# A change to a kernel

A Trainium2 kernel in raw Bass. Each change is traced through the code before it is run; then its result is given, and at the end why.

## The inputs

From the reference program:

~~~python
D_MODEL = 1024
BATCH = 1
SEQ = 512
DEPTH = 2
N_A_LAYERS = DEPTH // 2
N_B_LAYERS = DEPTH - N_A_LAYERS
N_HEADS = 8
A_HEAD_DIM = 64
A_QK_WIDTH = N_HEADS * 2 * A_HEAD_DIM
A_V_WIDTH = N_HEADS * 2 * A_HEAD_DIM
B_GROUPS = ((128, 1), (512, 4), (2048, 16))
B_NUM_GROUPS = len(B_GROUPS)
B_HEAD_DIM = 64
B_QK_WIDTH = B_NUM_GROUPS * N_HEADS * B_HEAD_DIM
B_OUT_WIDTH = N_HEADS * B_HEAD_DIM
Q_BLOCK = 128
REL_BUCKETS = 32
REL_MAX_EXACT = 16
REL_MAX_DIST = 2048
MOE_GROUPS = 4
MOE_EXPERTS_PER_GROUP = 8
MOE_EXPERTS = MOE_GROUPS * MOE_EXPERTS_PER_GROUP
MOE_TOP_K = 2
MOE_HIDDEN = 512
MOE_BLOCK = 128
EPS = 1e-6
kernel_name = 'hybrid_yoco_diffattn_dilated_hmoe'
_drawn_inputs = setup_inputs
def setup_inputs(seed: int = 0) -> dict:
    key = jax.random.key(seed)
    ks = jax.random.split(key, 28)
    D = D_MODEL
    def nrm(k, shape, scale):
        return jax.random.normal(k, shape, jnp.float32) * scale
    def gain(k, shape):
        return 1.0 + 0.02 * jax.random.normal(k, shape, jnp.float32)
    return {
        'x': nrm(ks[0], (BATCH, SEQ, D), 1.0),
        'c': nrm(ks[1], (BATCH, D), 1.0),
        'rel_bias': nrm(ks[2], (REL_BUCKETS, N_HEADS), 0.5),
        'ada_w': nrm(ks[3], (DEPTH, D, 6 * D), 0.02),
        'ada_b': nrm(ks[4], (DEPTH, 6 * D), 0.02),
        'norm_attn': gain(ks[5], (DEPTH, D)),
        'norm_ffn': gain(ks[6], (DEPTH, D)),
        'a_w_qkv': nrm(ks[7], (N_A_LAYERS, D, 2 * A_QK_WIDTH + A_V_WIDTH), D ** -0.5),
        'a_q_norm': gain(ks[8], (N_A_LAYERS, A_HEAD_DIM)),
        'a_k_norm': gain(ks[9], (N_A_LAYERS, A_HEAD_DIM)),
        'a_lambda': nrm(ks[10], (N_A_LAYERS, 4, A_HEAD_DIM), 0.1),
        'a_subln': gain(ks[11], (N_A_LAYERS, 2 * A_HEAD_DIM)),
        'a_w_o': nrm(ks[12], (N_A_LAYERS, A_V_WIDTH, D), A_V_WIDTH ** -0.5),
        'kv_norm': gain(ks[13], (D,)),
        'kv_ada_w': nrm(ks[14], (D, 2 * D), 0.02),
        'kv_ada_b': nrm(ks[15], (2 * D,), 0.02),
        'kv_w': nrm(ks[16], (D, 2 * B_QK_WIDTH), D ** -0.5),
        'kv_k_norm': gain(ks[17], (B_NUM_GROUPS, B_HEAD_DIM)),
        'b_w_q': nrm(ks[18], (N_B_LAYERS, D, B_QK_WIDTH), D ** -0.5),
        'b_q_norm': gain(ks[19], (N_B_LAYERS, B_NUM_GROUPS, B_HEAD_DIM)),
        'b_w_o': nrm(ks[20], (N_B_LAYERS, B_OUT_WIDTH, D), B_OUT_WIDTH ** -0.5),
        'moe_w_group': nrm(ks[21], (DEPTH, D, MOE_GROUPS), D ** -0.5),
        'moe_b_group': nrm(ks[22], (DEPTH, MOE_GROUPS), 0.01),
        'moe_w_expert': nrm(ks[23], (DEPTH, D, MOE_EXPERTS), D ** -0.5),
        'moe_b_expert': nrm(ks[24], (DEPTH, MOE_EXPERTS), 0.01),
        'moe_w_gate': nrm(ks[25], (DEPTH, MOE_EXPERTS, D, MOE_HIDDEN), D ** -0.5),
        'moe_w_up': nrm(ks[26], (DEPTH, MOE_EXPERTS, D, MOE_HIDDEN), D ** -0.5),
        'moe_w_down': nrm(ks[27], (DEPTH, MOE_EXPERTS, MOE_HIDDEN, D), MOE_HIDDEN ** -0.5),
    }
def setup_inputs(seed=0):
    import zlib
    import numpy as np
    out = dict(_drawn_inputs(seed))
    spreads = {}
    factors = {'norm_attn': 7.802,
     'a_q_norm': 8.0,
     'a_k_norm': 6.35,
     'a_subln': 3.907,
     'kv_norm': 8.0,
     'kv_ada_b': 6.49,
     'kv_k_norm': 8.0,
     'b_q_norm': 8.0,
     'moe_b_group': 3.868,
     'moe_b_expert': 5.536}
    for name, (base, spread) in spreads.items():
        noise = np.random.default_rng([zlib.crc32(name.encode()), seed]).standard_normal(out[name].shape)
        drawn = base * np.exp(spread * noise) if base else spread * noise
        out[name] = jnp.asarray(drawn.astype(out[name].dtype))
    for name, factor in factors.items():
        out[name] = (out[name] * factor).astype(out[name].dtype)
    return out
~~~

## The kernel

This version passes the check below. Parts that the changes do not touch are left out, as marked.

~~~python
import math
from contextlib import ExitStack
import numpy as np
import concourse.bass as bass
from concourse import mybir
F32 = mybir.dt.float32
I32 = mybir.dt.int32
ALU = mybir.AluOpType
ACT = mybir.ActivationFunctionType
AX = mybir.AxisListType
ds = bass.ds
P = 128
D = 1024
S = 512
LAYERS = 2
KC = D // P
TC = S // P
H = 8
DH = 64
GROUPS = 3
BUCKETS, MAX_EXACT, MAX_DIST = 32, 16, 2048
NG, PER_G, E, HID = 4, 8, 32, 512
NR = NG + E
EPS = 1e-6
# ... lines 25 to 31 stand in the diff
FALL = FDIST + 2 * P
C_ID, C_TRI, C_ONE = 0, 128, 256
C_IE, C_IG, C_AID, C_IOTA = 384, 416, 420, 428
C_KEY, C_THR, C_NUM, C_MEAN, C_EPS, C_32 = 556, 588, 610, 642, 770, 771
C_KCOL, C_NCOL, C_SEL, C_END = 772, 773, 774, 810
M_BAND, M_SAME, M_FLIP, M_END = 0, 128, 256, 384
V_C, V_NA, V_KN, V_KAB = 0, 8, 24, 32
V_QG, V_KG, V_SUB, V_BQ, V_BK = 48, 49, 50, 51, 54
# ... lines 40 to 62 stand in the diff
MOE_ORDER = moe_order()
MOE_AT = {b: n for n, b in enumerate(MOE_ORDER)}
# ... lines 65 to 89 left out
    for half, c in SEGMENTS[x % 5]:
# ... lines 91 to 93 left out
def block_order():
    mods = [("mod", 0, i) for i in range(N_MOD0)]
    order = mods[0:4] + [("kq", 0, 0), ("v", 0, 0)] + mods[4:7] + [("kq", 0, 1)] + mods[7:12] + [("v", 0, 1), ("kq", 0, 2)]
# ... lines 97 to 112 stand in the diff
PREVIOUS = [max([i for i in range(n) if SLOT[i] == SLOT[n]], default=None) for n in range(len(ORDER))]
def bucket_table():
    dist = np.concatenate([(S - 1) - np.arange(FDIST), 4 * (P - 1 - np.arange(2 * P))])
# ... lines 116 to 151 left out
        self.eng, self.sem, self.base, self.n, self.it, self.per = eng, sem, 0, 0, 0, 0
# ... lines 153 to 157 left out
        self.base, self.n, self.it, self.per = self.base + self.n, 0, it, per
    def leave(self, times):
        assert self.n == self.per, (self.n, self.per)
        self.base, self.n, self.it, self.per = self.base + self.per * times, 0, 0, 0
class Signal:
    def __init__(self, sem, base):
        self.sem, self.base = sem, base
    def __call__(self, value):
        return self.sem, value + self.base
def program(nc, t, const, masks, buckets, out):
    with ExitStack() as ctx:
        def sb(name, shape, dt=F32):
            return ctx.enter_context(nc.sbuf_tensor(name, shape, dt))
        def sem(name):
            return ctx.enter_context(nc.semaphore(name))
# ... lines 173 to 176 left out
        XN = sb("XN", [P, TC * D])
        HT = sb("HT", [P, KC * S])
        T = sb("T", [P, H * S])
        V = sb("V", [P, TC * GROUPS * HALF])
        W = sb("W", [P, 3840])
        C = sb("C", [P, C_END])
# ... lines 183 to 195 left out
        slot_gate, gatec = sb("slot_gate", [P, NB]), sb("gatec", [P, 1])
# ... lines 197 to 199 left out
        tok = sb("tok", [P, NB], I32)
        token = sb("token", [P, NB])
        eid = sb("eid", [P, E], I32)
        psum = ctx.enter_context(nc.psum_tensor("psum", [P, 8 * 512], F32))
        bank = [psum[:, 512 * i:512 * (i + 1)] for i in range(8)]
        tok_ov, dst_ov = (XN[:, OV_ROUNDS * E * i:OV_ROUNDS * E * (i + 1)].bitcast(I32) for i in range(2))
        gate_ov = XN[:, 2 * OV_ROUNDS * E:3 * OV_ROUNDS * E]
        ident, flip = C[:, C_ID:C_ID + P], V[:, 5376:5376 + P]
        tri, ones = C[:, C_TRI:C_TRI + P], C[:, C_ONE:C_ONE + P]
        x3 = X[:, :].rearrange("p (c n) -> p c n", c=TC)
        xn3 = XN[:, :].rearrange("p (c n) -> p c n", c=TC)
# ... lines 211 to 213 left out
        val = [V[:, 0:TC * w].rearrange("p (c n) -> p c n", c=TC) for w in vw]
        T3 = T[:, :].rearrange("p (h s) -> p h s", h=H)
        mods, kvm = (modall[:, 0:48], modall[:, 64:112]), modall[:, 48:64]
# ... lines 217 to 223 stand in the diff
        const_in, x_in, vec_in, bias_in, col_in = sem("const_in"), sem("x_in"), sem("vec_in"), sem("bias_in"), sem("col_in")
        setup_pe, setup_dve, setup_act = sem("setup_pe"), sem("setup_dve"), sem("setup_act")
        fb_out, hank_in = sem("fb_out"), sem("hank_in")
        dve_s, act_s, pool_s = sem("dve_step"), sem("act_step"), sem("pool_step")
        out_done, rw_clear = sem("out_done"), sem("rw_clear")
        counts = dict(
            ss_ready=TC, rms_arg=TC, rms_root=TC, xn_ready=TC, xt_pe=KC, ht_ready=KC,
            proj_pe=UNITS0, proj_free=UNITS0, sq_ready=16, ms_pe=16, q_root=16, qk_pe=0, qk_t=0,
            s_pe=STEPS0, logits=STEPS0, exps=STEPS0, probs=STEPS0, pt_pe=STEPS0, pt=STEPS0,
# ... lines 233 to 243 stand in the diff
        HTQ, HTP = (ring[:, i, :].rearrange("p (k s) -> p k s", k=KC) for i in (3, 4))
        work = ring[:, 4:6, :].rearrange("p a n -> p (a n)")
        N_TILES, N_STEPS = 24, 16
        SQ = [W[:, 2048 + S * i:2048 + S * (i + 1)] for i in range(2)]
        RS = W[:, 3072:3072 + S]
# ... lines 249 to 251 left out
        OU = XN[:, :].rearrange("p (k t n) -> p k t n", k=2, t=4)
# ... lines 253 to 278 left out
        sm = [dict(**{n: Signal(sems[n], l * k) for n, k in counts.items()},
# ... lines 280 to 317 left out
            return s["dn_pe"](2 * p + 2) if kind == "d" else s["gu_pe"](2 * p + 1 + (kind == "u"))
# ... lines 319 to 324 stand in the diff
            if p == NB - 1:
# ... lines 326 to 329 left out
        def _(sp):
            def used(n):
                kind, l, i = ORDER[n]
                s = sm[l]
                if kind == "mod" and i < 4:
                    sp.wait_ge(mod_pe, i + 1)
                elif kind == "mod":
                    sp.wait_ge(mod_sum, i - 3)
# ... lines 338 to 359 left out
            for l in range(LAYERS):
# ... lines 361 to 384 left out
                for i, (p, kind, half) in enumerate(MOE_ORDER):
# ... lines 386 to 388 left out
                    elif kind == "g":
                        if not ranked:
                            sp.wait_ge(*sm[l]["eid_ready"](1))
# ... lines 392 to 415 stand in the diff
                        del expert[r]
                most = sp.value_load(flag[0:1, 0:1], min_val=0, max_val=S)
                with sp.If(most > 0):
                    sp.wait_ge(*sm[l]["dn_pe"](2 * NB))
                    for b in range(OV_ROUNDS):
                        with sp.Fori(0, E) as e:
                            u0 = b * E
                            g, u, d = expert_weights(l, e)
                            sp.wait_ge(*ov[l]["dn_pe"](e + u0))
                            sp.dma_start(slot(0), g).then_inc(ov[l]["w"].sem, 16)
                            sp.dma_start(slot(1), u).then_inc(ov[l]["w"].sem, 16)
                            sp.dma_start(slot(2), d).then_inc(ov[l]["w"].sem, 16)
                    sp.wait_ge(*ov[l]["dn_pe"](OV_ROUNDS * E))
# ... lines 429 to 439 left out
        def _(pool):
# ... lines 441 to 456 left out
            for l in range(LAYERS):
# ... lines 458 to 470 left out
                else:
                    pool.wait_ge(*s["logits"](N_STEPS))
                gate_diag(ga_diag[l], mods[l][:, 16:24])
                pool.dma_start(rw3[:, :, 0:NG], t["moe_w_group"][l].rearrange("(p j) n -> p j n", j=KC)).then_inc(s["rw_in"].sem, 16)
                pool.dma_start(rw3[:, :, NG:NR], t["moe_w_expert"][l].rearrange("(p j) n -> p j n", j=KC)).then_inc(s["rw_in"].sem, 16)
                pool.dma_start(rbias[:, 0:NG], t["moe_b_group"][l:l + 1, :].broadcast_to([P, NG])).then_inc(s["rw_in"].sem, 16)
                pool.dma_start(rbias[:, NG:NR], t["moe_b_expert"][l:l + 1, :].broadcast_to([P, E])).then_inc(s["rw_in"].sem, 16)
                pool.wait_ge(*s["gate_pe"](1))
# ... lines 479 to 481 left out
                pool.wait_ge(*s["y_added"](1))
                pool.memset(V[:, 0:2 * D], 0.0).then_inc(s["g_zero"].sem, 1)
# ... lines 484 to 494 stand in the diff
                    pool.indirect_dma_start(V[:, b * D:(b + 1) * D], None, xn_d[l],
                                            bass.IndirectOffsetOnAxis(ap=rows, axis=0),
                                            bounds_check=last_token, oob_is_err=False).then_inc(signal, 16)
                def scatter(rows, b, signal):
                    pool.indirect_dma_start(ys_d[l], bass.IndirectOffsetOnAxis(ap=rows, axis=0),
                                            HT[:, b * D:(b + 1) * D], None,
                                            bounds_check=last_row, oob_is_err=False).then_inc(signal, 16)
# ... lines 502 to 515 stand in the diff
                    pool.wait_ge(*s["xr_pe"](2 * NB))
                    step(pool.memset(V[:, 0:2 * D], 0.0))
                    clear_rows(o["scat"].sem)
                    pool.wait_ge(*o["scat"](64))
                    pool.wait_ge(*o["tok"](OV_ROUNDS))
                    for b in range(OV_ROUNDS):
                        with pool.Fori(0, E) as e:
                            step.enter(e, 3)
                            u0 = b * E
                            pool.wait_ge(*o["xr_pe"](e * 2 + 2 * u0))
# ... lines 526 to 538 left out
        def _(act):
# ... lines 540 to 562 left out
            for l in range(LAYERS):
                s, o = sm[l], ov[l]
                mod, scl = mods[l], scls[:, l]
# ... lines 566 to 675 left out
                                    s["gate_row"].sem, 1)
                    for h in (6, 7):
                        head_out(h)
                else:
# ... lines 680 to 719 left out
                    def step_out(x):
                        hp, i = divmod(x, 4)
                        act.wait_ge(*s["o_pe"](x + 1))
                        to = OU[:, i // 2, hp, :]
# ... lines 724 to 753 left out
                            s["gate_row"].sem, 1)
# ... lines 755 to 783 left out
                act.activation(small2[:, 20:36], small2[:, 20:36], ACT.Exp).then_inc(s["route_e_done"].sem, 1)
                act.wait_ge(*s["route_e"](2))
                act.activation(small2[:, 36:40], small2[:, 36:40], ACT.Exp).then_inc(s["route_e_done"].sem, 1)
                act.wait_ge(*s["gate_pe"](2))
                for i in range(2):
                    act.activation(gf_row[:, HALF * i:HALF * (i + 1)], bank[5 + i], ACT.Identity).then_inc(s["gate_row"].sem, 1)
                if l == 0:
                    act.wait_ge(t1_pe, 1)
                    for i in range(2):
                        act.activation(T3[:, 4 * i:4 * i + 4, 0:P],
                                       bank[3 + i].rearrange("p (h n) -> p h n", h=4), ACT.Identity).then_inc(t1_copy, 1)
                def rows_t(e, b):
                    for r in range(2 if e else 1):
                        act.wait_ge(*s["xr_pe"](e * 2 + (r + 1)))
                        if r == 0 and e >= 2:
                            act.wait_ge(*s["gu_pe"](e * 2 - 2))
# ... lines 800 to 806 stand in the diff
                    act.wait_ge(*s["gu_pe"](e * 2 + 1))
                    if e:
                        act.wait_ge(*s["hid_pe"](e))
# ... lines 810 to 818 stand in the diff
                        rows_t(p + 2, p % 2)
                act.wait_ge(*s["flag_ready"](1))
                most = act.value_load(flag[0:1, 0:1], min_val=0, max_val=S)
                with act.If(most > 0):
                    for bb in range(OV_ROUNDS):
                        with act.Fori(0, E) as e:
                            u0 = bb * E
                            for r in range(2):
                                act.wait_ge(*o["xr_pe"](e * 2 + (2 * u0 + r + 1)))
# ... lines 828 to 832 left out
                                ins.then_inc(o["xr_t"].sem, 1)
                            act.wait_ge(*o["gu_pe"](e * 2 + (2 * u0 + 1)))
                            act.activation(four(HIDDEN), by_fours(bank[2]), ACT.Silu).then_inc(o["silu"].sem, 1)
        @block.vector
        def _(dve):
# ... lines 838 to 862 left out
            for l in range(LAYERS):
                s, o = sm[l], ov[l]
                mod, scl = mods[l], scls[:, l]
# ... lines 866 to 868 left out
                def normalised(root, ready, c, eights=False):
                    dve.wait_ge(*root(c + 1))
                    step(dve.reciprocal(small[:, 12 + c:13 + c], small[:, 8 + c:9 + c]))
                    to, x = xn3[:, c, :], x3[:, c, :]
                    if eights:
                        to, x = to.rearrange("p (j q) -> p j q", j=KC), x.rearrange("p (q j) -> p j q", j=KC)
# ... lines 875 to 894 left out
                def half_columns(u):
                    dve.wait_ge(half_red, u + 1)
                    for i in HALVES_AT[u]:
                        at = 4 * N_MOD0 + 2 * i
                        if 4 <= i < 12:
                            rows, at, of = ffn_half(i)
# ... lines 901 to 904 left out
                def mod_columns(i):
# ... lines 906 to 908 left out
                    if 6 <= i < 10:
                        rows, at, of = ffn_block(i)
# ... lines 911 to 1014 left out
                else:
# ... lines 1016 to 1033 left out
                    def tile_norm(n):
# ... lines 1035 to 1039 left out
                        to, a, b = kq_tile(n), bank[n % 2], RS
                        if g:
                            to, a, b = by_residue(to), a.rearrange("p (n r) -> p n r", r=4), b.rearrange("p (n r) -> p n r", r=4)
# ... lines 1043 to 1110 left out
                    dve.tensor_tensor(x3[:, c, cols], x3[:, c, cols], W[:, 0:HALF], ALU.add).then_inc(s["y_added"].sem, 1)
# ... lines 1112 to 1118 left out
                                      ALU.mult, ALU.add).then_inc(s["ht2_v"].sem, 1)
                dve.wait_ge(*s["route_pe"](2))
                dve.tensor_copy(LT[64:P, 256:512], bank[1][64:P, 0:256]).then_inc(s["ht2_v"].sem, 1)
                dve.wait_ge(*s["route_pe"](3))
                dve.wait_ge(*s["rw_in"](64))
                A = 2 * TC
# ... lines 1125 to 1132 left out
                M3 = W[:, 656:784].rearrange("p (c n) -> p c n", c=TC)
                ranks = bank[1][:, 0:TC * E].rearrange("p (c n) -> p c n", c=TC)
# ... lines 1135 to 1140 stand in the diff
                GE = W[:, 256:256 + A * (NB + 1)].rearrange("p (a n) -> p a n", n=NB + 1)
                OB = W[:, 432:432 + 2 * A * NB].rearrange("p (a n) -> p a n", n=2 * NB)
                over_total = W[:, 784:784 + E]
                above, below = W[0:E, 816:816 + E], W[0:E, 848:848 + E]
                key_col, rank_col = W[0:E, 880:881], W[0:E, 881:882]
# ... lines 1146 to 1164 left out
                dve.tensor_tensor(eg, gl, over(gmax, NG), ALU.subtract).then_inc(s["route_e"].sem, 1)
# ... lines 1166 to 1177 left out
                dve.tensor_tensor(M3, OH[0], OH[1], ALU.add).then_inc(s["picked"].sem, 1)
                dve.tensor_tensor(e21, m2, m1, ALU.subtract).then_inc(s["route_e"].sem, 1)
# ... lines 1180 to 1192 left out
                def across(a, n):
                    return a.unsqueeze(1).broadcast_to([P, n, E])
                dve.wait_ge(*s["rank_pe"](1))
# ... lines 1196 to 1217 stand in the diff
                step(dve.tensor_tensor(R3, R3, EQ, ALU.add))
                OH4, PR4 = (a.rearrange("p (i c) n -> p i c n", i=2) for a in (OHS, PR))
                step(dve.tensor_tensor(PR4, OH4, R3.unsqueeze(1).broadcast_to([P, 2, TC, E]), ALU.mult))
# ... lines 1221 to 1231 left out
                ins.then_inc(s["tab_f"].sem, 1)
# ... lines 1233 to 1235 left out
                dve.tensor_reduce(pen[:, 0:1], over_total, AX.X, ALU.max).then_inc(s["ranks_read"].sem, 1)
                def slot_table(value, n, to_gate, to_dst, to_tok, signal, at):
                    dve.tensor_copy(to_gate, value[:, n:2 * n])
                    if to_dst is not None:
                        dve.tensor_scalar(to_dst, value[:, 0:n], float(UNUSED), None, ALU.add)
                    step(dve.tensor_scalar(W[:, at:at + n], value[:, 0:n], float(UNUSED), None, ALU.add))
# ... lines 1242 to 1249 stand in the diff
                step(dve.tensor_tensor(token[:, :], W[:, 912:912 + NB], W[:, 912 + E:912 + E + NB], ALU.add))
                for c in range(TC):
                    ins = dve.tensor_scalar(TOKENS[:, c * P:(c + 1) * P], C[:, C_IOTA:C_IOTA + P], float(P * (c + 1)), None, ALU.add)
                step(ins)
                if l == 0:
# ... lines 1255 to 1268 stand in the diff
                    dve.tensor_tensor(four(HIDDEN), four(HIDDEN), by_fours(bank[4 + e % 2]), ALU.mult).then_inc(s["hid"].sem, 1)
                def hidden_t(e):
                    dve.wait_ge(*s["hid_pe"](e + 1))
                    if e:
                        dve.wait_ge(*s["dn_pe"](e * 2))
                    dve.tensor_copy(HIDDEN_T, bank[1][:, :]).then_inc(s["hid_t"].sem, 1)
                def pick(p):
                    if p >= 2:
                        dve.wait_ge(*s["sum_pe"](2 * TC * (p - 1)))
                    dve.tensor_scalar(PICK[p % 2], TOKENS, token[:, COLS[p]:COLS[p] + 1], None, ALU.is_equal).then_inc(s["picks"].sem, 1)
                def y_out(p):
                    if p == 0:
                        dve.wait_ge(*s["gate_row"](4))
                    else:
                        dve.wait_ge(*s["sum_pe"](2 * TC * p))
                    for hf in range(2):
                        cols = slice(hf * HALF, (hf + 1) * HALF)
                        dve.wait_ge(*s["dn_pe"](p * 2 + hf + 1))
                        dve.scalar_tensor_tensor(Y[:, cols], bank[6 + hf], slot_gate[:, COLS[p]:COLS[p] + 1],
                                                 gf_row[:, cols], ALU.mult, ALU.mult).then_inc(s["y_evac"].sem, 1)
                def add_sum(p, hf, c):
                    cols = slice(hf * HALF, (hf + 1) * HALF)
                    if p == 0:
                        dve.wait_ge(*s["y_added"](2 * TC))
# ... lines 1293 to 1296 left out
                def add_sums(p):
                    for hf in range(2):
# ... lines 1299 to 1305 stand in the diff
                    y_out(p)
# ... lines 1307 to 1337 left out
                        ins.then_inc(o["tab_f"].sem, 1)
# ... lines 1339 to 1342 left out
                        slot_table(bank[2][:, 0:2 * E], E, gate_ov[:, cols], dst_ov[:, cols], tok_ov[:, cols], o["tok"].sem, 3072 - 64)
# ... lines 1344 to 1378 left out
        def _(pe):
# ... lines 1380 to 1387 left out
            def mod_reduce(i):
# ... lines 1389 to 1394 left out
                if 6 <= i < 10:
                    rows, at, _ = ffn_block(i)
# ... lines 1397 to 1417 left out
            for l in range(LAYERS):
# ... lines 1419 to 1427 left out
                            ins.then_inc(s["xt2_pe"].sem, 1)
# ... lines 1429 to 1493 left out
                        ins.then_inc(s["s_pe"].sem, 1)
# ... lines 1495 to 1500 left out
                        ins.then_inc(s["pt_pe"].sem, 1)
# ... lines 1502 to 1517 left out
                            ins.then_inc(s["wo_pe"].sem, 1)
# ... lines 1519 to 1565 left out
                            ins.then_inc(s["gate_pe"].sem, 1)
# ... lines 1567 to 1585 left out
                else:
# ... lines 1587 to 1605 left out
                    def half_reduce(u):
# ... lines 1607 to 1610 left out
                        for i in HALVES_AT[u]:
                            at = 4 * N_MOD0 + 2 * i
                            pe.wait_ge(half_sum, i + 1)
                            if 4 <= i < 12:
                                rows, at, _ = ffn_half(i)
# ... lines 1616 to 1623 left out
                    for u in range(1, GROUPS * TC):
# ... lines 1625 to 1630 left out
                        for k in range(KC):
                            if u == TC:
                                pe.wait_ge(htp, k + 1)
                            rows = (HTP if g else ht3)[:, k, c * P:(c + 1) * P]
# ... lines 1635 to 1664 left out
                        ins.then_inc(s["qk_pe"].sem, 1)
# ... lines 1666 to 1685 left out
                        ins.then_inc(s["s_pe"].sem, 1)
# ... lines 1687 to 1693 left out
                        ins.then_inc(s["pt_pe"].sem, 1)
# ... lines 1695 to 1745 left out
                    ins.then_inc(s["gate_pe"].sem, 1)
# ... lines 1747 to 1763 left out
                            ins.then_inc(s["wo_pe"].sem, 1)
# ... lines 1765 to 1783 left out
                def stay_warm(n):
                    for _ in range(n):
                        pe.matmul(bank[7], ones, C[:, 0:512], start=True, stop=True)
# ... lines 1787 to 1793 left out
                            ins.then_inc(s["xt2_pe"].sem, 1)
# ... lines 1795 to 1799 left out
                        ins.then_inc(s["route_pe"].sem, 1)
# ... lines 1801 to 1803 left out
                pe.wait_ge(*s["y_added"](7))
# ... lines 1805 to 1808 left out
                for j in range(KC // 2):
                    pe.wait_ge(*s["ht2"](KC + j + 2))
                    pe.wait_ge(*s["ht2_v"](j + 1))
                    logit_part(bank[1], slice(256, 512), j)
                pe.wait_ge(*s["ht2"](KC + KC // 2 + 2))
                pe.wait_ge(*s["ht2_v"](KC // 2 + 1))
                for c in range(TC):
# ... lines 1816 to 1826 stand in the diff
                    pe.matmul(bank[0][:, 2 * E:3 * E], ones, m3[:, c, :], start=(c == 0), stop=(c == TC - 1))
                for c in range(TC):
                    ins = pe.matmul(bank[0][0:E, 3 * E:3 * E + 1], m3[:, c, :], ones[:, 0:1], start=(c == 0), stop=(c == TC - 1))
                ins.then_inc(s["rank_pe"].sem, 1)
                for c in range(TC - 1):
                    pe.matmul(bank[1][:, (c + 1) * E:TC * E], ones, m3[:, c, :].unsqueeze(1).broadcast_to([P, TC - 1 - c, E]),
                              start=(c == 0), stop=False)
# ... lines 1834 to 1871 stand in the diff
                    w = P // n
                    pe.wait_ge(*s["xr_t"](p * 2 + 1))
                    if p >= 2:
                        pe.wait_ge(*s["hid"](p - 1))
# ... lines 1876 to 1884 stand in the diff
                            arrived(pe, x)
                        for k in range(KC):
                            if p == 0 and i == 0 and k == 4:
                                pe.wait_ge(*s["ht2_v"](KC // 2 + 2))
                            for half, x in enumerate(at):
                                col = 2 * D + b * D + k * P + half * w
                                ins = pe.matmul(bank[2 + 2 * i + b][half * w:(half + 1) * w, :], V[:, col:col + w],
                                                slot3(x)[:, k, :], start=(k == 0), stop=(k == KC - 1))
                        ins.then_inc(s["gu_pe"].sem, 1)
                def hidden_t(p):
                    pe.wait_ge(*s["hid"](p + 1))
                    if p:
                        pe.wait_ge(*s["hid_t"](p))
                    for k in range(4):
                        ins = pe.transpose(bank[1][:, k * P:(k + 1) * P], HIDDEN[:, k * P:(k + 1) * P], ident)
                    ins.then_inc(s["hid_pe"].sem, 1)
                def down(p):
                    n = halves(p)
                    w = P // n
                    if p + 2 < NB:
                        rows(p + 2, 0)
                    at = [m + MOE_AT[p, "d", half] for half in range(n)]
                    for x in at:
                        arrived(pe, x)
                    pe.wait_ge(*s["hid_t"](p + 1))
                    if p:
                        pe.wait_ge(*s["y_evac"](p * 2))
                    for hf in range(2):
                        if hf and p + 2 < NB:
                            rows(p + 2, 1)
                        if hf and p == NB - 3:
                            hidden_t(NB - 2)
                        for k in range(4):
                            for half, x in enumerate(at):
                                col = k * P + half * w
                                ins = pe.matmul(bank[6 + hf][half * w:(half + 1) * w, :], HIDDEN_T[:, col:col + w],
                                                slot3(x, 4)[:, k, hf * HALF:(hf + 1) * HALF],
                                                start=(k == 0), stop=(k == 3))
                        ins.then_inc(s["dn_pe"].sem, 1)
                def token_sums(p):
                    pe.wait_ge(*s["picks"](p + 1))
                    for hf in range(2):
                        pe.wait_ge(*s["y_evac"](2 * p + hf + 1))
                        for c in range(TC):
                            if p < NB - 1 and hf * TC + c >= 2:
# ... lines 1930 to 1940 stand in the diff
                        token_sums(p)
                    elif p == NB - 2:
# ... lines 1943 to 1970 left out
                                ins.then_inc(o["xr_pe"].sem, 1)
# ... lines 1972 to 1997 left out
def kernel(**inputs):
# ... lines 1999 to 2008 left out
    const, masks, buckets = declare("const", c), declare("masks", m), declare("buckets", bucket_table())
# ... lines 2010 to 2013 left out
~~~

## The check

Each version is built for the chip and then run in the instruction-level simulator with its race detector on. The run must end, and the outputs must be finite and agree with the reference within bounds. A version can fail by a data race, a semaphore race, a deadlock, NaN or inf, wrong values, a read of memory that it has not written, or a refusal by the build. The simulator fills memory that was never written with NaN and refuses most reads of bytes that still belong to an earlier tile. The race detector takes semaphore waits and drains, with what follows from them, as order. Queue order serves between TensorE's matmuls and transposes, except in the row-tile case below; on another engine it does not order a compute instruction's write after an earlier compute instruction's read, whatever the distance. It also counts as data races, when nothing orders them, two engines on one PSUM bank and 32-partition quadrant, reads included; two matmuls from different row tiles of one tiling mode into one bank and quadrant; and two Pool instructions in which different Q7 cores both read or both write the same 16 partitions, the cores being counted from each operand's start partition. A wait on an engine's compute instruction covers its earlier compute instructions. Most reads of SBUF or PSUM bytes last written under another tensor's name are refused, padding included.

## Change 1, to the kernel above

~~~diff
--- before.py
+++ after.py
@@ -25,7 +25,7 @@
 LAM_INIT = 0.8 - 0.6 * math.exp(-0.3 * 0)
 NEG = -1e30
 RING = 6
-HOMES = (8, 9)
+HOMES = ((0, 1, 2, 5, 4, 3, 7, 6), (1, 2, 3, 4, 0, 7, 5, 8, 6))
 HALF = 512
 UNUSED = 4096
 FDIST = S + P
@@ -40,23 +40,25 @@
 V_END = 57
 N_MOD = 12 + 4 + 12
 MOE_BLOCKS = 3 * E
-FIXED = 1
+FIXED = 2
 WIDE, PAIRS, FOURS = 4, 6, 4
 NARROW = WIDE + 2 * PAIRS
 NB = WIDE + PAIRS + FOURS
-COLS = [0, 10, 1, 4, 5, 11, 2, 6, 7, 12, 3, 8, 9, 13]
+COLS = [0, 10, 1, 5, 2, 11, 6, 3, 12, 7, 4, 8, 9, 13]
 QP = P // 4
 OV_ROUNDS = 4
 def halves(p):
-    return 1 if COLS[p] < WIDE else 2 if COLS[p] < WIDE + PAIRS else 4
+    return 2 if COLS[p] == 0 else 1 if COLS[p] <= WIDE else 2 if COLS[p] < WIDE + PAIRS else 4
 def rank_of(p, half):
-    first = {1: COLS[p], 2: WIDE + 2 * (COLS[p] - WIDE), 4: NARROW + 4 * (COLS[p] - WIDE - PAIRS)}
+    if COLS[p] == 0:
+        return half
+    first = {1: FIXED + COLS[p] - 1, 2: FIXED + WIDE + 2 * (COLS[p] - WIDE - 1), 4: NARROW + 4 * (COLS[p] - WIDE - PAIRS)}
     return first[halves(p)] + half
 def moe_order():
     def gate_up(p):
         return [(p, kind, half) for kind in "gu" for half in range(halves(p))]
-    order = gate_up(0)
-    for p in range(NB):
+    order = gate_up(0) + [(0, "d", half) for half in range(halves(0))] + gate_up(1)
+    for p in range(1, NB):
         down = [(p, "d", half) for half in range(halves(p))]
         order += down + gate_up(p + 1) if p == NB - 2 else gate_up(p + 1) + down if p < NB - 2 else down
     return order
@@ -97,16 +99,16 @@
     order += mods[12:15] + [("kq", 0, 3)] + mods[15:17] + [("wo", 0, 0)] + mods[17:19] + [("wo", 0, 1)] + mods[19:]
     slots = [{"mod": i if i < 4 else (i - 4) % 3, "kq": (4, 3)[i % 2], "v": 5, "wo": 5 - i}[kind] for kind, _, i in order]
     order += [("moe", 0, i) for i in range(MOE_BLOCKS)]
-    slots += [i % HOMES[0] for i in range(MOE_BLOCKS)]
+    slots += [HOMES[0][i % len(HOMES[0])] for i in range(MOE_BLOCKS)]
     order += [("v", 1, 0), ("v", 1, 1), ("v", 1, 2), ("kq", 1, 0), ("kq", 1, 1)]
     slots += [0, 1, 2, 0, 1]
     order += [("kq", 1, i) for i in range(2, 2 * GROUPS)] + [("wo", 1, 0)]
     slots += [2, 0, 1, 2, 0]
     order += [("moe", 1, i) for i in range(MOE_BLOCKS)]
-    slots += [(i + 1) % HOMES[1] for i in range(MOE_BLOCKS)]
+    slots += [HOMES[1][i % len(HOMES[1])] for i in range(MOE_BLOCKS)]
     return order, slots
 ORDER, SLOT = block_order()
-LAST_IN_5 = max(i for i in range(MOE_BLOCKS) if i % HOMES[0] == 5)
+LAST_IN_5 = max(i for i in range(MOE_BLOCKS) if HOMES[0][i % len(HOMES[0])] == 5)
 AT = {b: n for n, b in enumerate(ORDER)}
 DMAS = [2 if kind == "kq" else 1 for kind, _, _ in ORDER]
 ARRIVED = [16 * sum(DMAS[i] for i in range(n + 1) if SLOT[i] == SLOT[n]) for n in range(len(ORDER))]
@@ -217,7 +219,7 @@
         fb_d = dram("bias_scratch", [H, FALL])
         xn_d = [dram(f"xn_scratch{l}", [S, D]) for l in range(LAYERS)]
         ys_d = [dram(f"expert_rows{l}", [2 * S, D]) for l in range(LAYERS)]
-        w_in = [sem(f"w_in{i}") for i in range(max(HOMES))]
+        w_in = [sem(f"w_in{i}") for i in range(max(max(homes) for homes in HOMES) + 1)]
         mod_pe, mod_part, mod_sum, half_sum = sem("mod_pe"), sem("mod_part"), sem("mod_sum"), sem("half_sum")
         mod_red, mod_col, half_red, half_col = sem("mod_red"), sem("mod_col"), sem("half_red"), sem("half_col")
         mod_ready = sem("mod_ready")
@@ -233,11 +235,11 @@
             o_pe=STEPS0, o_out=STEPS0, sub_arg=4, sub_root=4, sub_ready=4, ot_pe=H, ot_ready=H,
             wo_pe=2 * TC, y_added=2 * TC, x_re_in=16, diag=2, gate_pe=2, gate_row=4,
             ss2=TC, arg2=TC, root2=TC, xn2=TC, xt2_pe=KC, ht2=KC + KC // 2 + 2, ht2_v=KC // 2 + 2, xn_out=16,
-            rw_in=64, route_pe=3, route_e=2, route_e_done=2, picked=3, rank_pe=4, ranks_read=1,
+            rw_in=64, route_pe=3, route_e=2, route_e_done=2, picked=4, rank_pe=4, ranks_read=1,
             tab_f=1, tab_pe=1, tok_ready=1, eid_ready=1, flag_ready=1, g_zero=1,
             xr_pe=2 * NB, xr_t=2 * NB - 1, gu_pe=2 * NB, silu=NB, hid=NB, hid_pe=NB, hid_t=NB, dn_pe=2 * NB,
             y_evac=2 * NB, picks=NB, sum_pe=2 * TC * NB, summed=2 * TC * NB - TC, x_new=TC)
-        turns = dict(gath=[16 * ((NB + 1) // 2), 16 * (NB // 2)])
+        turns = dict(gath=[16 * ((NB - 1) // 2), 16 * (NB // 2)])
         sems = {n: sem(n) for n in counts}
         sems2 = {n: [sem(f"{n}{i}") for i in range(2)] for n in turns}
         t1_in, t1_pe, t1_copy = sem("t1_in"), sem("t1_pe"), sem("t1_copy")
@@ -319,6 +321,8 @@
         XR = [V[:, D * i:D * (i + 1)] for i in range(2)]
         HIDDEN, HIDDEN_T = V[:, 4 * D:4 * D + HALF], V[:, 4 * D + HALF:5 * D]
         Y = V[:, 5 * D:6 * D]
+        FIRST = V[:, 4 * D + HALF:5 * D]
+        T1_MASKS, T1_HANKEL = V[:, 4 * D:4 * D + 3 * P], V[:, 5 * D:6 * D]
         PICK = [W[:, 2048:2560], W[:, 512:1024]]
         TOKENS = W[:, 2560:3072]
         def sum_bank(p, hf, c):
@@ -392,24 +396,24 @@
                             ranked = True
                         expert[r] = sp.value_load(eid[0:1, r:r + 1], min_val=0, max_val=E - 1)
                     g, u, d = expert_weights(l, expert[r])
-                    if l == 1 and i == 2:
-                        sp.wait_ge(*sm[1]["qk_pe"](N_TILES))
-                    elif l == 1 and i == 3:
-                        sp.wait_ge(*sm[1]["s_pe"](N_STEPS))
-                    elif l == 1 and i == 4:
-                        sp.wait_ge(*sm[1]["pt_pe"](N_STEPS))
-                    if i == 5:
-                        sp.wait_ge(*sm[l]["gath"][0](16))
-                    if SLOT[m + i] == RING and PREVIOUS[m + i] is None or l == 1 and i == 5:
-                        if l == 0:
-                            sp.wait_ge(t1_copy, 3)
+                    home, first = SLOT[m + i], i < len(HOMES[l])
+                    if first and home == 6:
                         sp.wait_ge(*sm[l]["xn_out"](16))
+                        sp.wait_ge(*sm[l]["xr_pe"](2))
+                    elif first and home == 7:
+                        sp.wait_ge(*sm[l]["wo_pe"](2 * TC))
+                    elif first and home == 8:
+                        sp.wait_ge(*sm[l]["y_added"](2 * TC))
+                        sp.wait_ge(*sm[l]["gate_pe"](2))
+                    elif first and home == (3, 5)[l]:
                         sp.wait_ge(*sm[l]["route_pe"](2))
-                    elif (l, i) in ((0, 7), (1, 6)):
-                        sp.wait_ge(*sm[l]["wo_pe"](2 * TC))
-                    elif l == 1 and i == 7:
-                        sp.wait_ge(*sm[1]["y_added"](2 * TC))
-                        sp.wait_ge(*sm[1]["gate_pe"](2))
+                    if l == 1 and first and home in (3, 4, 5):
+                        sp.wait_ge(*sm[1][("qk_pe", "s_pe", "pt_pe")[home - 3]]((N_TILES, N_STEPS, N_STEPS)[home - 3]))
+                    if l == 0 and i == 4:
+                        sp.wait_ge(*sm[0]["wo_pe"](2 * TC))
+                        sp.dma_start(T1_MASKS, masks).then_inc(t1_in, 16)
+                        hankel4 = bass.AP(fb_d.tensor, FDIST, [[1, P], [FALL, H], [1, P]])
+                        sp.dma_start(T1_HANKEL.rearrange("p (h s) -> p h s", h=H), hankel4).then_inc(t1_in, 16)
                     slot_free(m + i)
                     sp.dma_start(slot(m + i), {"g": g, "u": u, "d": d}[kind]).then_inc(w_in[SLOT[m + i]], 16)
                     if kind == "d":
@@ -484,11 +488,6 @@
                 pool.wait_ge(*s["xn2"](TC))
                 pool.dma_start(xn_d[l].rearrange("(c p) n -> p c n", p=P), xn3).then_inc(s["xn_out"].sem, 16)
                 pool.wait_ge(*s["xn_out"](16))
-                if l == 0:
-                    pool.wait_ge(*s["xt2_pe"](KC))
-                    pool.dma_start(XN[:, 0:3 * P], masks).then_inc(t1_in, 16)
-                    hankel4 = bass.AP(fb_d.tensor, FDIST, [[1, P], [FALL, H], [1, P]])
-                    pool.dma_start(XN[:, 1024:1024 + H * P].rearrange("p (h s) -> p h s", h=H), hankel4).then_inc(t1_in, 16)
                 pool.wait_ge(*s["g_zero"](1))
                 last_token, last_row = pool.to_reg(S - 1), pool.to_reg(2 * S - 1)
                 def gather(rows, b, signal):
@@ -502,14 +501,13 @@
                 def column(p):
                     return slice(COLS[p], COLS[p] + 1)
                 pool.wait_ge(*s["tok_ready"](1))
-                for p in range(2):
-                    gather(tok[:, column(p)], p, s["gath"][p].sem)
+                for p in (1, 2):
+                    gather(tok[:, column(p)], p % 2, s["gath"][p % 2].sem)
                 pool.wait_ge(*s["flag_ready"](1))
-                for p in range(NB):
+                for p in range(1, NB - 2):
                     b = p % 2
-                    if p + 2 < NB:
-                        pool.wait_ge(*s["xr_pe"](p * 2 + 2))
-                        gather(tok[:, column(p + 2)], b, s["gath"][b].sem)
+                    pool.wait_ge(*s["xr_pe"](p * 2 + 2))
+                    gather(tok[:, column(p + 2)], b, s["gath"][b].sem)
                 most = pool.value_load(flag[0:1, 0:1], min_val=0, max_val=S)
                 with pool.If(most > 0):
                     main_step, step = step, Steps(pool, o["step"].sem)
@@ -800,7 +798,7 @@
                         for q in range(4):
                             k = 4 * r + q
                             ins = act.activation(V[:, 2 * D + b * D + k * P:2 * D + b * D + (k + 1) * P],
-                                                 bank[0][:, q * P:(q + 1) * P], ACT.Identity,
+                                                 bank[0 if e else 7][:, q * P:(q + 1) * P], ACT.Identity,
                                                  bias=mod[:, 24 + k:25 + k], scale=scl[:, 1, k:k + 1])
                         ins.then_inc(s["xr_t"].sem, 1)
                 def silu(e, b):
@@ -810,9 +808,13 @@
                     act.activation(four(HIDDEN), by_fours(bank[2 + b]),
                                    ACT.Silu).then_inc(s["silu"].sem, 1)
                 rows_t(0, 0)
+                if l == 0:
+                    act.wait_ge(t1_copy, 3)
                 silu(0, 0)
                 rows_t(1, 1)
-                for p in range(NB):
+                rows_t(2, 0)
+                silu(1, 1)
+                for p in range(1, NB):
                     if p + 1 < NB:
                         silu(p + 1, (p + 1) % 2)
                     if p + 2 < NB:
@@ -1135,6 +1137,7 @@
                 R2, OV = W[:, 3328:3456], W[:, 3456:3584]
                 key, rank, base, extra = (W[:, 3584 + 32 * i:3616 + 32 * i] for i in range(4))
                 wide_more, wide_base = (W[:, 784 + 32 * i:816 + 32 * i] for i in (3, 4))
+                first_at, fixed_less = W[:, 3776:3784], W[:, 3784:3816]
                 at_slot, n_ge, at_row, over_by = (W[:, 3712 + 8 * i:3720 + 8 * i] for i in range(4))
                 ov_row = W[:, 3744:3744 + A * OV_ROUNDS]
                 PR = W[:, 0:A * E].rearrange("p (a n) -> p a n", n=E)
@@ -1196,22 +1199,29 @@
                 total = bank[0][:, 2 * E:3 * E]
                 dve.scalar_tensor_tensor(key, total, float(E), C[:, C_KEY:C_KEY + E], ALU.mult, ALU.add)
                 step(dve.tensor_scalar(key_col, bank[0][0:E, 3 * E:3 * E + 1], float(E), C[0:E, C_KCOL:C_KCOL + 1], ALU.mult, ALU.add))
-                dve.tensor_scalar(above, key[0:E, :], key_col, None, ALU.is_lt).then_inc(s["picked"].sem, 1)
                 num = C[0:E, C_NUM:C_NUM + E]
                 step(dve.tensor_scalar(below, key[0:E, :], key_col, None, ALU.is_gt))
                 step(dve.tensor_reduce(rank_col, below, AX.X, ALU.add))
                 dve.tensor_scalar(below, num, rank_col, C[0:E, C_NCOL:C_NCOL + 1], ALU.is_equal, ALU.mult).then_inc(s["picked"].sem, 1)
+                dve.tensor_scalar(above, key[0:E, :], key_col, None, ALU.is_lt).then_inc(s["picked"].sem, 1)
                 dve.wait_ge(*s["rank_pe"](3))
-                step(dve.tensor_copy(rank, bank[2][:, 64:64 + E]))
-                dve.tensor_scalar(extra, rank, float(NARROW), float(QP), ALU.is_lt, ALU.mult)
-                dve.scalar_tensor_tensor(base, rank, float(NARROW), rank, ALU.min, ALU.add)
+                dve.tensor_copy(eid[:, :], bank[0][:, 0:E]).then_inc(s["eid_ready"].sem, 1)
+                step(dve.scalar_tensor_tensor(first_at.rearrange("p (c e) -> p c e", c=TC), M3[:, :, 0:FIXED], float(-P),
+                                              ranks[:, :, 0:FIXED], ALU.mult, ALU.add))
+                dve.tensor_tensor(FIRST.rearrange("p (a n) -> p a n", n=2 * QP),
+                                  C[:, C_IOTA:C_IOTA + 2 * QP].unsqueeze(1).broadcast_to([P, A, 2 * QP]),
+                                  first_at.unsqueeze(2).broadcast_to([P, A, 2 * QP]), ALU.is_equal).then_inc(s["picked"].sem, 1)
+                dve.wait_ge(*s["rank_pe"](4))
+                step(dve.tensor_scalar(rank, bank[2][:, 64:64 + E], float(-FIXED), None, ALU.add))
+                dve.tensor_scalar(extra, rank, float(NARROW - FIXED), float(QP), ALU.is_lt, ALU.mult)
+                dve.scalar_tensor_tensor(base, rank, float(NARROW - FIXED), rank, ALU.min, ALU.add)
                 dve.tensor_scalar(wide_more, rank, float(WIDE), float(2 * QP), ALU.is_lt, ALU.mult)
-                step(dve.tensor_scalar(wide_base, rank, float(WIDE), 2.0, ALU.min, ALU.mult))
+                dve.tensor_scalar(fixed_less, rank, 0.0, float(-2 * QP), ALU.is_lt, ALU.mult)
+                step(dve.tensor_scalar(wide_base, rank, 0.0, float(WIDE), ALU.max, ALU.min))
                 dve.tensor_tensor(extra, extra, wide_more, ALU.add)
-                step(dve.tensor_tensor(base, base, wide_base, ALU.add))
+                step(dve.scalar_tensor_tensor(base, wide_base, 2.0, base, ALU.mult, ALU.add))
+                step(dve.tensor_tensor(extra, extra, fixed_less, ALU.add))
                 R3, OV3 = (a.rearrange("p (c n) -> p c n", c=TC) for a in (R2, OV))
-                dve.wait_ge(*s["rank_pe"](4))
-                dve.tensor_copy(eid[:, :], bank[0][:, 0:E]).then_inc(s["eid_ready"].sem, 1)
                 dve.tensor_tensor(OV3, ranks, across(extra, TC), ALU.subtract)
                 step(dve.scalar_tensor_tensor(R3, across(base, TC), float(QP), ranks, ALU.mult, ALU.add))
                 step(dve.tensor_scalar(EQ, OV3, float(QP), 8192.0, ALU.is_ge, ALU.mult))
@@ -1242,8 +1252,14 @@
                     step(dve.tensor_scalar(W[:, at + E:at + E + n], W[:, at:at + n], float(S), float(-S), ALU.is_ge, ALU.mult))
                     dve.tensor_tensor(to_tok, W[:, at:at + n], W[:, at + E:at + E + n], ALU.add).then_inc(signal, 1)
                 dve.wait_ge(*s["tab_pe"](1))
-                slot_table(bank[2][:, 0:2 * NB], NB, slot_gate[:, :], None, tok[:, :], s["tok_ready"].sem, 912)
+                slot_table(bank[0][:, 256:256 + 2 * NB], NB, slot_gate[:, :], None, tok[:, :], s["tok_ready"].sem, 912)
                 dve.wait_ge(*s["tok_ready"](1))
+                dve.wait_ge(*s["xr_pe"](2))
+                for q in range(4):
+                    k = 4 + q
+                    ins = dve.tensor_scalar(V[:, 2 * D + k * P:2 * D + (k + 1) * P], bank[3][:, q * P:(q + 1) * P],
+                                            scl[:, 1, k:k + 1], mod[:, 24 + k:25 + k], ALU.mult, ALU.add)
+                ins.then_inc(s["ht2_v"].sem, 1)
                 dve.wait_ge(*s["ranks_read"](1))
                 dve.tensor_scalar(flag[:, :], pen[:, 0:1], float(-QP), 0.0, ALU.add, ALU.max).then_inc(s["flag_ready"].sem, 1)
                 dve.wait_ge(*s["flag_ready"](1))
@@ -1255,14 +1271,8 @@
                     def every_head(a):
                         return a.unsqueeze(1).broadcast_to([P, H, P])
                     dve.wait_ge(t1_copy, 2)
-                    dve.tensor_tensor(T3[:, :, P:2 * P], T3[:, :, 0:P], every_head(XN[:, P:2 * P]), ALU.add)
-                    dve.tensor_tensor(T3[:, :, 2 * P:3 * P], T3[:, :, 2 * P:3 * P], every_head(XN[:, 0:P]), ALU.add).then_inc(t1_copy, 1)
-                dve.wait_ge(*s["xr_pe"](2))
-                for q in range(4):
-                    k = 4 + q
-                    ins = dve.tensor_scalar(V[:, 2 * D + k * P:2 * D + (k + 1) * P], bank[1][:, q * P:(q + 1) * P],
-                                            scl[:, 1, k:k + 1], mod[:, 24 + k:25 + k], ALU.mult, ALU.add)
-                ins.then_inc(s["ht2_v"].sem, 1)
+                    dve.tensor_tensor(T3[:, :, P:2 * P], T3[:, :, 0:P], every_head(T1_MASKS[:, P:2 * P]), ALU.add)
+                    dve.tensor_tensor(T3[:, :, 2 * P:3 * P], T3[:, :, 2 * P:3 * P], every_head(T1_MASKS[:, 0:P]), ALU.add).then_inc(t1_copy, 1)
                 def hidden(e):
                     dve.wait_ge(*s["silu"](e + 1))
                     dve.wait_ge(*s["gu_pe"](e * 2 + 2))
@@ -1299,7 +1309,12 @@
                         for c in range(TC):
                             add_sum(p, hf, c).then_inc(s["summed"].sem, 1)
                 hidden(0)
-                for p in range(NB - 2):
+                hidden_t(0)
+                pick(0)
+                y_out(0)
+                add_sums(0)
+                hidden(1)
+                for p in range(1, NB - 2):
                     hidden_t(p)
                     pick(p)
                     hidden(p + 1)
@@ -1816,11 +1831,17 @@
                     ins = pe.matmul(bank[2][:, c * NR:(c + 1) * NR], LT[:, c * P:(c + 1) * P], C[:, C_SEL:C_SEL + NR],
                                     start=True, stop=True)
                 ins.then_inc(s["route_pe"].sem, 1)
-                stay_warm(4)
+                stay_warm(2)
                 pe.wait_ge(*s["diag"](2))
                 for i in range(2):
                     ins = pe.matmul(bank[5 + i], ones, ga_diag[l][:, 4 * i:4 * i + 4, :], start=True, stop=True)
                 ins.then_inc(s["gate_pe"].sem, 1)
+                if l == 0:
+                    pe.wait_ge(t1_in, 32)
+                    for i in range(2):
+                        ins = pe.matmul(bank[3 + i], T1_MASKS[:, 2 * P:3 * P], T1_HANKEL[:, S * i:S * (i + 1)],
+                                        start=True, stop=True)
+                    ins.then_inc(t1_pe, 1)
                 pe.wait_ge(*s["picked"](1))
                 m3 = W[:, 656:784].rearrange("p (c n) -> p c n", c=TC)
                 for c in range(TC):
@@ -1834,38 +1855,34 @@
                 pe.matmul(bank[1][:, E:TC * E], tri, m3[:, 1:TC, :], start=False, stop=True)
                 pe.matmul(bank[1][:, 0:E], tri, m3[:, 0, :], start=True, stop=True).then_inc(s["rank_pe"].sem, 1)
                 pe.wait_ge(*s["picked"](2))
+                pe.matmul(bank[0][:, 0:E], ones[0:E, :], W[0:E, 848:848 + E], start=True, stop=True).then_inc(s["rank_pe"].sem, 1)
+                pe.wait_ge(*s["picked"](3))
                 pe.matmul(bank[2][:, 64:64 + E], ones[0:E, :], W[0:E, 816:816 + E], start=True, stop=True).then_inc(s["rank_pe"].sem, 1)
-                pe.wait_ge(*s["picked"](3))
-                pe.matmul(bank[0][:, 0:E], ones[0:E, :], W[0:E, 848:848 + E], start=True, stop=True).then_inc(s["rank_pe"].sem, 1)
+                pe.wait_ge(*s["picked"](4))
                 if l == 0:
-                    pe.wait_ge(t1_in, 32)
-                    for i in range(2):
-                        ins = pe.matmul(bank[3 + i], XN[:, 2 * P:3 * P], XN[:, 1024 + S * i:1024 + S * (i + 1)],
-                                        start=True, stop=True)
-                    ins.then_inc(t1_pe, 1)
-                stay_warm(3 if l == 0 else 5)
+                    pe.wait_ge(t1_copy, 2)
+                for r in range(2):
+                    for q in range(4):
+                        k = 4 * r + q
+                        for c in range(TC):
+                            ins = pe.matmul(bank[(7, 3)[r]][:, q * P:(q + 1) * P], xn3[:, c, k * P:(k + 1) * P],
+                                            FIRST[:, c * P:(c + 1) * P], start=(c == 0), stop=(c == TC - 1))
+                    ins.then_inc(s["xr_pe"].sem, 1)
                 ob = W[:, 432:432 + 4 * TC * NB].rearrange("p (a n) -> p a n", n=2 * NB)
                 pe.wait_ge(*s["tab_f"](1))
                 for a in range(2 * TC):
-                    ins = pe.matmul(bank[2][:, 0:2 * NB], W[:, 2048 + a * P:2048 + (a + 1) * P], ob[:, a, :],
+                    ins = pe.matmul(bank[0][:, 256:256 + 2 * NB], W[:, 2048 + a * P:2048 + (a + 1) * P], ob[:, a, :],
                                     start=(a == 0), stop=(a == 2 * TC - 1))
                 ins.then_inc(s["tab_pe"].sem, 1)
-                stay_warm(9)
-                pe.wait_ge(*s["tok_ready"](1))
-                pe.wait_ge(*s["ranks_read"](1))
-                if l == 0:
-                    pe.wait_ge(t1_copy, 2)
                 m = AT["moe", l, 0]
                 def rows(p, r):
                     b = p % 2
                     if r == 0:
-                        pe.wait_ge(*s["gath"][b](16 * (p // 2 + 1)))
-                    if p:
-                        pe.wait_ge(*s["xr_t"](p * 2 + r - 1))
-                    to = bank[1] if (p, r) == (0, 1) else bank[0]
+                        pe.wait_ge(*s["gath"][b](16 * ((p + 1) // 2)))
+                    pe.wait_ge(*s["xr_t"](p * 2 + r - 1))
                     for q in range(4):
                         k = 4 * r + q
-                        ins = pe.transpose(to[:, q * P:(q + 1) * P], V[:, b * D + k * P:b * D + (k + 1) * P], ident)
+                        ins = pe.transpose(bank[0][:, q * P:(q + 1) * P], V[:, b * D + k * P:b * D + (k + 1) * P], ident)
                     ins.then_inc(s["xr_pe"].sem, 1)
                 def gate_up(p, between=None):
                     b, n = p % 2, halves(p)
@@ -1876,9 +1893,7 @@
                     for i, kind in enumerate("gu"):
                         if p >= 2:
                             pe.wait_ge(*s["summed"](2 * TC * (p - 2) + 7 + i))
-                        if i and p == 0:
-                            rows(1, 0)
-                        elif i and between is not None:
+                        if i and between is not None:
                             hidden_t(between)
                         at = [m + MOE_AT[p, kind, half] for half in range(n)]
                         for x in at:
@@ -1930,11 +1945,16 @@
                                 pe.wait_ge(*s["summed"](2 * TC * p + hf * TC + c - 1))
                             pe.matmul(sum_bank(p, hf, c), PICK[p % 2][:, c * P:(c + 1) * P], Y[:, hf * HALF:(hf + 1) * HALF],
                                       start=True, stop=True).then_inc(s["sum_pe"].sem, 1)
+                gate_up(0)
+                pe.wait_ge(*s["tok_ready"](1))
+                pe.wait_ge(*s["ranks_read"](1))
+                hidden_t(0)
                 for r in range(2):
-                    rows(0, r)
-                gate_up(0)
-                rows(1, 1)
-                for p in range(NB):
+                    rows(1, r)
+                down(0)
+                token_sums(0)
+                gate_up(1)
+                for p in range(1, NB):
                     if p < NB - 2:
                         gate_up(p + 1, between=p)
                         down(p)
~~~

### Trace

1. Hunks in order.
- Constants: `HOMES` becomes two slot tuples; `FIXED = 2`; `COLS`, `halves`, `rank_of` and `moe_order` change, with block 0 now two fixed experts and its downs before block 1.
- Slots and counts: slots use the tuples; `w_in` count is max home + 1; `picked=4`; `gath` totals change.
- Names: `FIRST` = V[4608:5120], `T1_MASKS` = V[4096:4480], `T1_HANKEL` = V[5120:6144].
- SP: new first-use waits; t1 loads at i == 4.
- Pool: t1 loads removed; gathers only for p = 1..13.
- ACT: bank 7 for e = 0; `t1_copy` 3 wait; `rows_t(2, 0)` and `silu(1, 1)` peeled.
- DVE: `above`/`below` order, `first_at`, `FIRST`, new `rank`/`base`/`extra`; table read from bank 0 at 256; second half of block 0 read from bank 3.
- PE: t1 matmuls earlier; one-hot products replace the block 0 transposes; table into bank 0; block 0 peeled.

2. Packing on the host side. COLS 0 holds ranks 0 and 1. COLS 1..4 give `FIXED + COLS - 1` = 2..5. COLS 5..9 give 6, 8, .., 14, in pairs covering 6..15. COLS 10..13 give 16, 20, 24, 28, four each. 2+4+10+16 = 32 experts. Blocks begin g0 g1 u0 u1 d0 d1 (i = 0..5), then g of p = 1. Consistent.

3. Gathers. gath[0] serves p = 2,4,..,12: six, and (14-1)//2 = 6. gath[1] serves 1,3,..,13: seven. The PE wait `16 * ((p + 1) // 2)` gives 16 at p = 1, 16 at p = 2, 112 at p = 13. The pool loop p = 1..11 waits `xr_pe(p * 2 + 2)` and gathers p + 2 up to 13. Counts close.

4. Can SP deadlock on t1? PE waits `t1_in` 32 before the rank matmuls. SP reaches i == 4 with only fixed blocks, needing `wo_pe(2 * TC)`, which precedes routing. The first block whose expert is ranked is i = 6, needing `eid_ready`, after PE passed t1. Slot 6 is i = 7 for layer 0 and i = 8 for layer 1, waiting `xr_pe(2)`, which needs no late weights. No cycle in the printed lines; the body of `slot_free` is partly left out.

5. Does t1 data survive in V? `T1_MASKS` overlaps HIDDEN, and ACT waits `t1_copy` 3 before `silu(0, 0)`. `T1_HANKEL` lies on Y; DVE writes Y in `y_out(0)` after its own wait on `t1_copy` 2, which follows `t1_pe`. `FIRST` starts at 4608, past the masks' 4480. HIDDEN_T is copied after `hid_pe(1)`, later in PE's completion order than `xr_pe(2)`. The old use of `flip` at V[5376] and where `LT` lives are in left-out lines.

6. PSUM banks. DVE reads bank 2 for `rank` after `rank_pe(4)`; gate_up(0) writes bank 2 only after PE's `tab_f` wait, which follows that read. Bank 0's `eid` copy also precedes `tab_f`, so the table write at 256 is ordered. Banks 3 and 4 were read by ACT for t1; PE waits `t1_copy` 2 before writing bank 3. Bank 7 is read by ACT after `xr_pe(1)`, when PE writes bank 3 and then bank 0; `down(0)` comes after `hid_t(1)`, hence after the `xr_t` increments. Banks 5 and 6 were read for `gf_row` earlier on ACT than `xr_t`. No conflict found.

7. Direct product for block 0. `TOKENS` is `C_IOTA + P * (c + 1)`; for tokens 0..511 the iota runs -128..-1. `first_at` = ranks - 128 for a chosen token and ranks ≥ 0 otherwise, so equality with -128..-65 hits only chosen tokens with rank 0..63. FIRST[:, c*P:(c+1)*P] has expert 0 in columns 0..63 and expert 1 in 64..127. lhsT xn3 [tokens, features] times that gives features by slots, as the transpose gave. Operands are legal: one PSUM input, fp32 matmul.

8. Loop order. PE: gate_up(0), hidden_t(0), rows(1), down(0) with rows(2), token_sums(0), gate_up(1). ACT: silu(0), rows_t(1), rows_t(2), silu(1). rows(1,0) waits `xr_t(1)`, rows(2,0) waits `xr_t(3)`; ACT's rows_t(2) needs `gu_pe(2)`. silu(1) needs `gu_pe(3)` and `hid_pe(1)`. DVE takes hidden(0), hidden_t(0), pick(0), y_out(0), add_sums(0), hidden(1). Later blocks alternate as before. No cycle.

9. Does the slot table agree with the columns? Old code on raw rank r: base = min(r,16) + r + 2·min(r,4), so r = 0 → 0, 1 → 4, 4 → 16, 16 → 40, 31 → 55. In units of QP = 32, column = base // 4, covering 0..13.

10. New code with r' = r - 2: base = min(r',14) + r' + 2·clamp(r',0,4).
- r = 0: -4. r = 1: -2.
- r = 2: 0. r = 3: 4. r = 5: 12.
- r = 6: 4+4+8 = 16. r = 15: 34.
- r = 16: 14+14+8 = 36. r = 31: 14+29+8 = 51.

The host packing needs 0, 2, 4, 8, 16, 20, .., 38, 40, .., 55. Every value is exactly 4 too small: 128 slots, one whole column. `R3 = base*QP + ranks` adds nothing back; `EQ` adds 8192 only on overflow.

11. Could unchanged code absorb it? `GE` has NB + 1 thresholds per pick and the table NB columns, the layout of adjacent differences. With old slots 0..127 in column 0 and an iota starting at -128, row = slot - P·n_ge with n_ge = 1 fits. Slots -128..-1 would then have n_ge = 0: the row still matches but no column does, and rank 2 falls into column 0. One unchanged threshold set cannot put both old slot 0 and new slot -128 in column 0 while new slot 0 goes to column 1, unless an unseen line depends on `FIXED`. The threshold table and lines 1221 to 1231 are left out.

12. Capacity: fixed 32+64-64 = 32, plus QP = 64; wide 96+32 = 128; pairs 64; fours 32. Right, so only the origin is off. With it off, column 0's gates and tokens belong to the rank 2 expert while its hidden rows come from experts 0 and 1; each later column is computed with a neighbouring column's experts. All values stay finite.

13. Weighing: ordering, banks and counts close where printed. The one thing not closed is the origin of `base`, 128 slots low on every run; the only escape is an unseen line that scales with `FIXED`. How hidden key constants order the two fixed experts is a second, smaller doubt of the same class. The forecast is finite outputs with tokens combined under the wrong experts.

Verdict before the run: it gives wrong values (chance of passing: 42 in 100).

### Result

The version failed with a data race.

~~~text
PsumBankConflict: PSUM bank conflict (core 0): PE WRITE(psum) and the earlier DVE READ(psum) both use PSUM bank 0, partitions 0-31, and nothing orders them: the earlier instruction is DVE instruction #543 and engine PE is only synchronized with DVE instructions through #540.
Prior Instruction I-4744 : DVE TensorTensor wait:S[dve_step]>=236 out=[dt.float32@W_set+784:[[3840, 128], [1, 32]]] in=[dt.float32@psum_set+64:[[4096, 128], [1, 32]], dt.float32@W_set+3680:[[3840, 128], [1, 32]]] op=AluOpType.subtract  update:S[dve_step]++1
Current Instruction I-8198 :  PE Matmult wait:S[tab_f]>=1 out=[dt.float32@psum_set+256:[[4096, 128], [1, 28]]] in=[dt.float32@W_set+432:[[3840, 128], [1, 28]], dt.float32@W_set+2048:[[3840, 128], [1, 128]]] start_tensor_calc=True stop_tensor_calc=False tile_size=(128, 128) tile_position=(0, 0) 
~~~

## Trying a fix

The earlier instruction, I-4744 (DVE #543), subtracts W+3680, which is `extra`, from psum+64, which is `total` in bank 0, and writes W+784, `over_total`. The current one, I-8198, is the first table matmul into `bank[0][:, 256:256 + 2 * NB]`. Its only new wait is `tab_f`, and PE is synchronized with DVE only through #540, so the subtraction is unordered. Before the change the table went to bank 2, and PE waited for `ranks_read` before its next write to bank 0. The change moved the table but left that wait behind `gate_up(0)`. One repair is to order the `total` read before the table. `ranks_read` rides on the reduction of `over_total`, which follows the subtraction. Bank 2 would instead meet `gate_up(0)` before the table is read.

~~~diff
--- before.py
+++ after.py
@@ -1871,4 +1871,5 @@
                 ob = W[:, 432:432 + 4 * TC * NB].rearrange("p (a n) -> p a n", n=2 * NB)
                 pe.wait_ge(*s["tab_f"](1))
+                pe.wait_ge(*s["ranks_read"](1))
                 for a in range(2 * TC):
                     ins = pe.matmul(bank[0][:, 256:256 + 2 * NB], W[:, 2048 + a * P:2048 + (a + 1) * P], ob[:, a, :],
~~~

DVE increments `ranks_read` before it waits for `tab_pe`, so PE can take the wait ahead of the table without a visible cycle, and no count changes. The bank 0 conflict closes. The larger risk is hidden behind it: the new `base` gives -4 and -2 for ranks 0 and 1, while the old one began at 0. If the left-out threshold lines keep the old origin, wrong values follow. Chance of passing: 42 in 100.

The patched version gave wrong values.

~~~text
output 0 (1, 512, 1024): relative error 5.859e-01 (under 2e-2 is asked for); farthest at (0, 383, 584): -6.135451793670654 for 30.896860122680664
~~~

### A second try, on top of the first

The first cause held: the bank conflict is gone, and a fault behind it now shows. The run ends with finite values, relative error 5.859e-01, the class steps 10 and 13 predict. The host packing needs starts 0 and 2 for the fixed ranks and 4, 8, 12, 16, 20 from rank 2 on. With `rank` lowered by `FIXED`, `base` gives -4 and -2, then 0, 4, 8, 12, 16: the first two terms, `min(rank, NARROW - FIXED)` and `rank`, each lose `FIXED` = 2 against raw rank, and nothing gives it back. Times `QP`, every slot is 128 low, one column. The left-out thresholds likely keep the old origin, slot 0 in column 0. The repair adds `2 * FIXED` to `base` before `R3`; `extra` is already right and stays.

~~~diff
--- before.py
+++ after.py
@@ -1221,4 +1221,5 @@
                 dve.tensor_tensor(extra, extra, wide_more, ALU.add)
                 step(dve.scalar_tensor_tensor(base, wide_base, 2.0, base, ALU.mult, ALU.add))
+                step(dve.tensor_scalar(base, base, float(2 * FIXED), None, ALU.add))
                 step(dve.tensor_tensor(extra, extra, fixed_less, ALU.add))
                 R3, OV3 = (a.rearrange("p (c n) -> p c n", c=TC) for a in (R2, OV))
~~~

With 4 added, ranks 0, 1, 2, 6, 16 and 31 start at 0, 2, 4, 20, 40 and 55, as `rank_of` asks, so tokens and gates meet their own experts. The added instruction stands between stepped ones and outside any runtime loop, so no loop count changes. What remains is whether the left-out keys rank experts 0 and 1 first, and the left-out threshold lines. Chance of passing: 77 in 100.

The patched version passed the check.

The second run passed, so both edits together cure the two faults; the first run shows the `ranks_read` wait alone removes the bank conflict. The patched version was not run on a chip. The change is kept whole. The later `ranks_read` wait on PE is now redundant. That the left-out thresholds kept slot 0 in column 0 was marked likely; the pass bears it out.

## Why change 1 failed

The rule is the check's and the PSUM page's: two engines on one bank and quadrant need an order between them, reads included, so disjoint columns do not help. Before the change a separate bank for the table protected these lines.

The second fault's rule is that slots and the thresholds that read them must share one origin. Here the lowered rank took `2 * FIXED` from `base`, and neither `base` nor the thresholds made up for it.

On a chip an overlap would raise `PSUM_COLLISION` and the read could return wrong data, as the Trainium skill's PSUM page measures. Whether these two overlap in time is not run.

The trace in hindsight. Step 6 went wrong. It closed bank 0 with "Bank 0's `eid` copy also precedes `tab_f`, so the table write at 256 is ordered". That took the `eid` copy for the last DVE read of bank 0.

The printed code gave reason to doubt it. `total` is in bank 0, and `dve.tensor_reduce(pen[:, 0:1], over_total, ...)` raises `ranks_read` in a line after the `tab_f` increment. What that wait protected was never asked.

Steps 9, 10 and 12 found the second fault. The race stopped the first check before it could show; with the race gone the run gave wrong values, and with the origin restored the patched version passed. So the unseen line that step 11 left open as an escape did not absorb the shift. Step 13 carries step 6's error on: "ordering, banks and counts close where printed" is false for bank 0, and so the origin of `base` was not the one thing left open.

To carry over. When a change moves a matmul's output to another PSUM bank or places a write ahead of a wait, list every read and write by another engine in that bank and the quadrants written, at any column, and check that each is ordered against the new write. Ask what each wait left behind the new write used to protect.
